# A change to a kernel

A Trainium2 kernel in Tile. Each change is traced through the code before it is run; then its result is given, and at the end why.

## The inputs

From the reference program:

~~~python
D_MODEL = 1024
BATCH = 1
SEQ = 1024
DEPTH = 1
MEM_LEN = 256
EPS = 1e-6
CHUNK = 64
SSD_D_INNER = D_MODEL
SSD_HEAD_DIM = 64
SSD_HEADS = SSD_D_INNER // SSD_HEAD_DIM
SSD_GROUPS = 2
SSD_STATE = 128
SSD_CONV = 4
SSD_CONV_CH = SSD_D_INNER + 2 * SSD_GROUPS * SSD_STATE
DT_MIN = 1e-3
DT_MAX = 1e-1
GLA_HEADS = 4
GLA_DK = D_MODEL // 2
GLA_DV = D_MODEL
GLA_HEAD_K = GLA_DK // GLA_HEADS
GLA_HEAD_V = GLA_DV // GLA_HEADS
GLA_GATE_RANK = 16
GLA_TAU = 16.0
XATTN_HEADS = 4
XATTN_HEAD_DIM = D_MODEL // XATTN_HEADS
D_FF = -((-8 * D_MODEL) // (3 * 256)) * 256
IN_SIZES = (SSD_D_INNER, SSD_CONV_CH, SSD_HEADS,
            GLA_DK, GLA_DK, GLA_DV, GLA_DV, GLA_GATE_RANK,
            D_MODEL, D_MODEL)
IN_WIDTH = sum(IN_SIZES)
kernel_name = "hybrid_ssd_gla_gated_merge_block"
~~~

The reference program's inputs, by name, type and shape:

~~~text
x: float32 [1, 1024, 1024]
mem: float32 [1, 256, 1024]
norm_mix: float32 [1, 1024]
w_in: float32 [1, 1024, 7712]
ssd_conv_w: float32 [1, 4, 1, 1536]
ssd_conv_b: float32 [1, 1536]
ssd_dt_bias: float32 [1, 16]
ssd_A_log: float32 [1, 16]
ssd_D: float32 [1, 16]
ssd_norm: float32 [1, 1024]
gla_w_a2: float32 [1, 16, 512]
gla_b_a: float32 [1, 512]
gla_norm: float32 [1, 256]
w_up_ssd: float32 [1, 1024, 1024]
w_up_gla: float32 [1, 1024, 1024]
w_o: float32 [1, 1024, 1024]
norm_xattn: float32 [1, 1024]
norm_mem: float32 [1, 1024]
w_xq: float32 [1, 1024, 1024]
w_xkv: float32 [1, 1024, 2048]
w_xo: float32 [1, 1024, 1024]
norm_ffn: float32 [1, 1024]
w_ffn_in: float32 [1, 1024, 5632]
w_ffn_out: float32 [1, 2816, 1024]
norm_final: float32 [1024]
~~~

## The kernel

This version passes the check below. Parts that the changes do not touch are left out, as marked.

~~~python
import math
from contextlib import ExitStack
import concourse.bass as bass
import concourse.tile as tile
from concourse import mybir
from concourse._compat import with_exitstack
from concourse.masks import make_identity
F32 = mybir.dt.float32
F32R = mybir.dt.float32r
I32 = mybir.dt.int32
AF = mybir.ActivationFunctionType
ALU = mybir.AluOpType
AX = mybir.AxisListType
P = 128
TOK = 1024
D = 1024
NB = D // P
HALF = TOK // 2
MEM = 256
EPS = 1e-6
Z0, XBC0, DT0, Q0, K0, V0, R0, A0, GS0, GG0 = 0, 1024, 2560, 2576, 3088, 3600, 4624, 5648, 5664, 6688
D_FF = 2816
KP = D_FF // 256
CH = 128
NCH = TOK // CH
NH = 16
GH = 8
TAU = 16.0
XSC = 256 ** -0.5
QSC = 128 ** -0.5
PRIO = 1000
AHEAD = 200
CHAIN = ("B11", "B21", "T1", "B22", "T2", "T3", "T4")
SPACED = ("B11", "T2", "T1", "B21", "T3", "B22", "T4")
class Tensor:
    def __init__(s, e, now):
        s.e, s.now = e, now
    def matmul(s, o, x, y, **kw):
        s.now[0] += math.prod(y.shape[1:]) / 2400 * (1 if y.dtype == F32R else 4)
        return s.e.matmul(o, x, y, **kw)
    def transpose(s, o, x, i):
        s.now[0] += x.shape[0] / 600
        return s.e.transpose(o, x, i)
class Meter:
    def __init__(s, e, now, fixed, each):
        s.e, s.now, s.fixed, s.each, s.t = e, now, fixed, each, 0.0
    def after(s, ap):
        return max(s.t, s.now[0]) + s.fixed + s.each * math.prod(ap.shape[1:])
    def __getattr__(s, name):
        f = getattr(s.e, name)
        def call(*a, **kw):
            s.t = s.after(kw["out"] if "out" in kw else a[0])
            return f(*a, **kw)
        return call
@with_exitstack
def block_kernel(ctx: ExitStack, tc: tile.TileContext, t: dict, out: bass.AP):
    nc = tc.nc
    now = [0.0]
    PE, ACT, SP = Tensor(nc.tensor, now), nc.scalar, nc.sync
    DVE, POOL = Meter(nc.vector, now, 0.06, 1.04e-3), Meter(nc.gpsimd, now, 0.08, 2.25e-3)
    def either(ap, slack=0.0):
        return POOL if POOL.after(ap) - slack < DVE.after(ap) else DVE
    def pool(name, bufs=1, space=None, stack=None):
        kw = {"reuse_waits": "tile"} if space is None else {"space": space}
        return (stack or ctx).enter_context(tc.tile_pool(name=name, bufs=bufs, **kw))
# ... lines 66 to 69 left out
    def dram(name, *shape):
        return dr.tile(list(shape), F32, name=name, tag=name)
# ... lines 72 to 74 left out
    xbc_d = dram("xbc_d", 1536, TOK)
    sz_d = dram("sz_d", D, TOK)
    q_d = dram("q_d", 512, TOK)
    k_d = dram("k_d", 512, TOK)
# ... lines 79 to 90 left out
    def acc():
        return ps.tile([P, 512], F32, name="acc", tag="acc", bufs=4)
    def bank(dt=F32):
        return ps.tile([P, 512], dt, name="bank", tag="bank", bufs=4)
# ... lines 95 to 98 left out
    ALL = slice(0, HALF)
    half = lambda j: slice(j * HALF, (j + 1) * HALF)
    opst, auxst = ExitStack(), ExitStack()
    slots = {}
    def open_slots(key, n, stack):
        slots[key] = (pool(f"sl{len(slots)}{key}", n, stack=stack), n)
    def slot(key, shape=(P, 2, TOK), dt=F32, name="sl"):
        pl, n = slots[key]
        return pl.tile(list(shape), dt, name=name, tag="sl", bufs=n)
# ... lines 108 to 114 left out
    rbc = vp.tile([P, TOK], F32, name="rbc")
# ... lines 116 to 120 left out
    ident = cp.tile([P, P], F32, name="ident")
    make_identity(nc, ident)
    triu = cp.tile([P, P], F32, name="triu")
    ones = cp.tile([P, P], F32, name="ones")
# ... lines 125 to 127 left out
    mhalf = cp.tile([P, 8], F32, name="mhalf")
    POOL.memset(mhalf, -0.5)
    gcol, at = {}, 0
    cols = cp.tile([P, 2, 112], F32, name="cols")
    def load_rows(which, aps):
        rows = stg.tile([P, P], F32, name="rows", tag="rows", bufs=2)
# ... lines 134 to 139 left out
        def turn():
            p = bank()
            PE.transpose(p[:, :at], rows[:at, :], ident[:at, :at])
            DVE.tensor_copy(cols[:, which, :at], p[:, :at])
        return turn
    turn_first = load_rows(0, (("norm_mem", t["norm_mem"]), ("norm_mix", t["norm_mix"])))
    def col(name, i=0):
        which, at = gcol[name]
        return cols[:, which, at + i:at + i + 1]
    dcol = cp.tile([P, NB], F32, name="dcol")
    dtb = cp.tile([P, NH], F32, name="dtb")
    alog = cp.tile([P, NH], F32, name="alog")
    dd = cp.tile([P, NH], F32, name="dd")
    def late_constants():
        SP.dma_start(dd, t["ssd_D"].partition_broadcast(P))
        SP.dma_start(dtb, t["ssd_dt_bias"].partition_broadcast(P))
        SP.dma_start(alog, t["ssd_A_log"].partition_broadcast(P))
    def rsqrt(o, v, scale):
        DVE.tensor_scalar(o, v, scale, EPS, ALU.mult, ALU.add)
        POOL.tensor_tensor(o, o, mhalf[:, :o.shape[1]], ALU.pow)
    diag = [cp.tile([P, P], F32, name=f"diag{i}") for i in range(2)]
    def spread(p, r, n):
        for c in range(n):
            d = diag[c % 2]
            DVE.tensor_scalar(d, ident, r[:, c:c + 1], None, ALU.mult)
            PE.matmul(p[:, c * P:(c + 1) * P], ones, d, start=True, stop=True)
    def split(src, hi, lo, e=None):
        ACT.activation(hi, src, AF.Copy)
        sub(e or DVE, lo, src, hi)
    def wring():
        return [wp.tile([P, 640], F32R, name=n, tag=n, bufs=3)[:, :528] for n in ("whi", "wlo")]
    class Operands:
        PLAN = {"B11": (((0, 0),), (0, 0), None),
# ... lines 173 to 178 left out
        def __init__(s, hb, kh, first=None, key="op", swap=0, last_key=None, order=None):
            s.B, s.kh, s.key, s.done, s.swap = {}, kh, key, 0, swap
            s.order = order or tuple(s.PLAN)
            s.last_key = last_key or key
            s.steps = s.build(hb, kh, first or (lambda *a: None))
        def upto(s, n):
            while s.done < min(n, 7 * s.kh):
                next(s.steps)
                s.done += 1
        def __getitem__(s, name):
            s.upto((s.order.index(name) + 1) * s.kh)
            return s.B[name]
        def build(s, hb, kh, first):
            blk = hb if callable(hb) else lambda: hb
            for name in s.order:
                new, of, comb = s.PLAN[name]
                o = s.B[name] = [slot(s.last_key if name == "T4" else s.key, (P, kh, HALF), F32R, name=name + x) for x in "hl"]
                for k in range(kh):
                    q = lambda ij: blk()[ij[0] * kh + k][:, half(ij[1] ^ s.swap)]
                    for ij in new:
                        first(ij[0] * kh + k, ij[1] ^ s.swap, q(ij))
# ... lines 200 to 203 left out
    class Unit:
        BANK = {"B11": "x", "B21": "x", "T1": "w", "B22": "w", "T2": "y", "T3": "y", "T4": "y"}
        def __init__(s, W, row0, c0, kh=4, post=None, key="aux", okey=None, side=None):
            s.W, s.row0, s.c0, s.kh, s.post, s.key, s.okey, s.side = W, row0, c0, kh, post, key, okey or key, side or key
            s.raw = s.S1 = s.S2 = None
        def load(s):
            if s.raw is None:
                s.raw = slot(s.key, (P, 2 * s.kh, 256), name="raw")
                SP.dma_start(s.raw, s.W[s.row0:s.row0 + 256 * s.kh, s.c0:s.c0 + 256].rearrange("(k p) c -> p k c", p=P))
        def a(s, i, j):
            return s.raw[:, j * s.kh:(j + 1) * s.kh, i * P:(i + 1) * P]
        def left(s, name):
            A11, A12, A21, A22 = s.a(0, 0), s.a(0, 1), s.a(1, 0), s.a(1, 1)
            e = either(A11, 2.0)
            if name in ("T1", "T2") and s.S1 is None:
                s.S1 = sums[s.side].tile([P, s.kh, P], F32, name="sa", tag="sa", bufs=2)
                add(e, s.S1, A21, A22)
            if name in ("T2", "B22") and s.S2 is None:
                s.S2 = sums[s.side].tile([P, s.kh, P], F32, name="sa", tag="sa", bufs=2)
# ... lines 223 to 228 left out
        def out(s):
            s.o = slot(s.okey, name="o")
        def q(s, i, j):
            return s.o[:, i, half(j)]
        def fin(s, i, j):
            if s.post:
                posts[(s, i, j)] = None
        def step(s, name, B, cs=ALL, again=False):
# ... lines 237 to 278 left out
        def done(s, name, cs=ALL):
            ij = {"B21": (0, 0), "T3": (1, 1), "T4": (1, 0)}.get(name)
            if name in ("B22", "T2"):
                ij = (0, 1) if s.u else None
                s.u = True
            if ij and cs == ALL:
                s.fin(ij[0], ij[1] ^ s.swap)
    class PartUnit(Unit):
        def __init__(s, base, *a, **kw):
            super().__init__(*a, **kw)
            s.base = base
# ... lines 290 to 304 left out
    def settle(*key):
        k = key if key else next(iter(posts), None)
        if k in posts:
            del posts[k]
            u, i, j = k
            u.post(i, j, u.q(i, j))
    def settle_all():
        while posts:
            settle()
    def settled(us):
        return lambda k, j, ap: settle(us[k // 2], k % 2, j)
    def group(units, B, then=(), nxt=None, frm=6, products=7):
# ... lines 317 to 334 left out
        for u in then:
            u.load()
    def run(main, *rest, prio=0):
        owed = [0.0] * len(rest)
        for _ in main:
            for i, (g, rate) in enumerate(rest):
                owed[i] += rate
                while owed[i] >= 1.0:
                    owed[i] -= 1.0
                    with tc.high_priority(offset=prio):
                        next(g, None)
    def chain(gs):
        for g in gs:
            yield from g
    def drain(g):
        for _ in g:
            pass
    def singles(units, B, then=()):
        for u, nxt in zip(units, list(units[1:]) + [None]):
            yield from group([u], B, [nxt] if nxt else then)
    def store_rows(dst, func=None):
        def mk(base):
            def post(i, j, ap):
                if func is not None:
                    ACT.activation(ap, ap, func)
                SP.dma_start(dst[base + i * P:base + (i + 1) * P, half(j)], ap)
            return post
        return mk
    def w_in_units(c0, n, mk):
        return [Unit(t["w_in"], 0, c0 + 256 * u, post=mk(256 * u)) for u in range(n)]
    class Stats:
        def __init__(s, pl, tag="sq", bufs=1):
            s.pl, s.tag, s.bufs = pl, tag, bufs
            s.sum = pl.tile([P, TOK], F32, name="ssum", tag="ssum", bufs=1)
            s.r = cp.tile([P, NCH], F32, name="rstd", tag="rstd", bufs=2)
            s.n = [0, 0]
        def take(s, j, ap, cs=ALL):
            dst = s.sum[:, half(j)][:, cs]
            if s.n[j] == 0:
                ACT.activation(dst, ap, AF.Square)
            else:
                q = s.pl.tile([P, HALF], F32, name="sq", tag=s.tag, bufs=s.bufs)[:, cs]
                ACT.activation(q, ap, AF.Square)
                add(either(q), dst, dst, q)
            s.n[j] += 1
        def close(s, j, cs=range(4)):
            p = bank()
            for c in cs:
                PE.matmul(p[:, c:c + 1], s.sum[:, (4 * j + c) * P:(4 * j + c + 1) * P], ones[:, :1], start=True, stop=True)
            rsqrt(s.r[:, 4 * j + cs[0]:4 * j + cs[-1] + 1], p[:, cs[0]:cs[-1] + 1], 1.0 / D)
        def rows(s, j):
            p = bank()
            spread(p, s.r[:, 4 * j:4 * j + 4], 4)
            ACT.activation(s.sum[:, half(j)], p, AF.Copy)
    xt = [slot("op", name="xt") for _ in range(4)]
    kv_raw, kv_bank = {}, [acc]
    def load_kv_w(c0):
        kv_raw[c0] = slot("op", (P, NB, 256), name="raw")
        SP.dma_start(kv_raw[c0], t["w_xkv"][:, c0:c0 + 256].rearrange("(k p) c -> p k c", p=P))
    def load_x(a):
        SP.dma_start(xt[a], t["x"][a * 256:(a + 1) * 256, :].rearrange("(a p) d -> p a d", p=P))
# ... lines 396 to 403 left out
    turn_rest = load_rows(1, (("norm_xattn", t["norm_xattn"]), ("norm_ffn", t["norm_ffn"]),
                              ("ssd_norm", t["ssd_norm"]), ("conv_b", t["ssd_conv_b"]), ("conv_w", t["ssd_conv_w"]),
                              ("b_a", t["gla_b_a"]), ("gla_norm", t["gla_norm"])))
    hs = [slot("aux", name="hs") for _ in range(4)]
    blocks = lambda ss: [b[:, i] for b in ss for i in range(2)]
    hb = blocks(hs)
    xr = cp.tile([P, NCH], F32, name="xr")
    mss = cp.tile([P, 2], F32, name="mss")
# ... lines 412 to 416 left out
    for k in range(NB):
        p = bank()
        for a in range(2):
            PE.transpose(p[:, a * P:(a + 1) * P], mt[:, a, k * P:(k + 1) * P], ident)
        ACT.activation(mh[:, k], p[:, :MEM], AF.Copy, scale=col("norm_mem", k))
        DVE.scalar_tensor_tensor(ml[:, k], p[:, :MEM], col("norm_mem", k), mh[:, k], ALU.mult, ALU.subtract)
    for a in range(2):
        ACT.activation(msq, wide(mt[:, a]), AF.Square, accum_out=mss[:, a:a + 1])
    rsqrt(mss, mss, 1.0 / D)
    mbc = ep.tile([P, MEM], F32, name="mbc")
    def kv_unit(c0):
# ... lines 428 to 450 left out
        s = stg.tile([P, 2, 256], F32, name="kvs", tag="st")
        for i in range(2):
            if c0 < D:
                mul(DVE, s[:, i], pa[i][:, :256], mbc)
            else:
                ACT.activation(s[:, i], pa[i][:, :256], AF.Copy, scale=mss[:, i:i + 1])
        if c0 < D:
            SP.dma_start(kT_d[c0:c0 + 256, :].rearrange("(i p) m -> p i m", p=P), s)
        else:
            SP.dma_start(vm_d[:, c0 - D:c0 - D + 256].rearrange("(i p) c -> p i c", p=P), s)
    def x_steps():
# ... lines 462 to 465 left out
        for j in range(2):
# ... lines 467 to 471 left out
            spread(p, xr[:, 4 * j:4 * j + 4], 4)
            ACT.activation(rbc[:, half(j)], p, AF.Copy)
            yield
            for k in range(NB):
# ... lines 476 to 478 left out
                for a in range(4):
                    c = 4 * j + a
                    PE.transpose(p[:, a * P:(a + 1) * P], xt[c // 2][:, c % 2, k * P:(k + 1) * P], ident)
                DVE.scalar_tensor_tensor(hb[k][:, half(j)], p, col("norm_mix", k), rbc[:, half(j)], ALU.mult, ALU.mult)
                ACT.activation(xs[:, k % 4], p, AF.Copy)
                if k % 4 == 3:
                    SP.dma_start(xT_d[(k - 3) * P:(k + 1) * P, half(j)].rearrange("(k p) s -> p k s", p=P), xs)
                yield
    B = Operands(hb, 4)
    w_in = t["w_in"]
    dt_t = ep.tile([P, NCH, NH], F32, name="dt_t")
    a1_t = ep.tile([P, NCH, NH], F32, name="a1_t")
    HW = 264
    vraw = {}
    def load_v(pr):
        if pr not in vraw:
            rr = vraw[pr] = [vp.tile([P, 4, 2 * HW], F32, name="vraw", tag=f"vraw{h}") for h in range(2)]
            for i in range(2):
                v0 = V0 + 512 * pr + 256 * i
                a0 = (DT0, A0)[pr] + 8 * i
                for h in range(2):
                    for c0, n, o in ((v0, 256, i * HW), (a0, 8, i * HW + 256)):
                        SP.dma_start(rr[h][:, :, o:o + n],
                                     w_in[512 * h:512 * h + 512, c0:c0 + n].rearrange("(k p) c -> p k c", p=P))
        return vraw[pr]
    def v_steps():
        for pr in range(2):
# ... lines 506 to 508 left out
            s = {ij: vp.tile([P, 4, HW], F32, name="vq", tag=f"vq{ij[0]}{ij[1]}") for ij in
                 ((0, 0), (0, 1), (1, 0), (1, 1))}
            small = (dt_t, a1_t)[pr]
            def vfin(i, j, ap):
                SP.dma_start(v_d[half(j), 512 * pr + 256 * i:512 * pr + 256 * i + 256]
                             .rearrange("(a p) c -> p a c", p=P), ap[:, :, :256])
                POOL.tensor_copy(small[:, 4 * j:4 * j + 4, 8 * i:8 * i + 8], ap[:, :, 256:])
            sa = vp.tile([P, 4, HW], F32, name="vsa", tag="vsa")
# ... lines 517 to 560 left out
    load_v(0)
    for n in range(12):
        next(kvg)
        if n > 1:
            for _ in range(3 if n < 6 else 2):
                next(xg, None)
        if n > 5:
            B.upto(n - 5)
    drain(xg)
    turn_rest()
    vg = v_steps()
    kv_bank[0] = bank
    run(vg, (kvg, 1.2))
    late_constants()
    st0.close()
    st1.close()
    st2 = ExitStack()
    gp = pool("gprep", 1, stack=st2)
    cs = ep.tile([P, P], F32, name="cs")
    dec = ep.tile([P, P], F32, name="dec")
    ec = ep.tile([P, P], F32, name="ec")
    dtv = ep.tile([P, NCH, NH], F32, name="dtv")
    ebm = ep.tile([P, 4, NCH], F32, name="ebm")
    ebl = ep.tile([P, 4, NCH], F32, name="ebl")
    ewl = ep.tile([P, 4, NCH], F32, name="ewl")
    def conv(u, unit):
        cv = cvp.tile([P, 2, TOK], F32, name="cv", tag="cv", bufs=2)
        for i in range(2):
            b = 2 * u + i
            row, c = unit.o[:, i], cv[:, i]
            tap = lambda m: col("conv_w", m * 12 + b)
            ACT.activation(c, row, AF.Identity, scale=tap(3), bias=col("conv_b", b))
            for m in range(3):
                s_ = 3 - m
                DVE.scalar_tensor_tensor(c[:, s_:], row[:, :TOK - s_], tap(m), c[:, s_:], ALU.mult, ALU.add)
                yield
            ACT.activation(c, c, AF.Silu)
            SP.dma_start(xbc_d[b * P:(b + 1) * P, :], c)
    def ssd_prep():
        bc = lambda r_: r_.unsqueeze(1).to_broadcast([P, NCH, NH])
        xb, e, l, q = (gp.tile([P, NCH, NH], F32, name=n, tag=n) for n in ("xb", "ex", "ln", "po"))
        m = gp.tile([P, NCH, NH], I32, name="pm", tag="pm")
        add(DVE, xb, dt_t, bc(dtb))
        ACT.activation(e, xb, AF.Abs)
        ACT.activation(e, e, AF.Exp, scale=-1.0)
        ACT.activation(l, e, AF.Ln, bias=1.0)
        DVE.tensor_scalar(q, e, -0.25, 1.0 / 3.0, ALU.mult, ALU.add)
        mul(DVE, q, q, e)
        DVE.tensor_scalar(q, q, -1.0, 0.5, ALU.mult, ALU.add)
        mul(DVE, q, q, e)
        DVE.tensor_scalar(q, q, -1.0, 1.0, ALU.mult, ALU.add)
        mul(DVE, q, q, e)
        DVE.tensor_scalar(m, e, 0.02, None, ALU.is_lt)
        DVE.copy_predicated(l, m, q)
        DVE.scalar_tensor_tensor(dtv, xb, 0.0, l, ALU.max, ALU.add)
        ea = gp.tile([P, NH], F32, name="ea", tag="ea")
        ACT.activation(ea, alog, AF.Exp)
        a = gp.tile([P, NCH, NH], F32, name="adt", tag="adt")
        DVE.scalar_tensor_tensor(a, dtv, -1.0, bc(ea), ALU.mult, ALU.mult)
        for i in range(2):
            POOL.tensor_copy(dcol[i * 64:(i + 1) * 64], dd[i * 64:(i + 1) * 64].rearrange("p (j a) -> p a j", a=2)[:, i])
        af = a.rearrange("p c h -> p (c h)")
        yield
        p1, p2, p3 = bank(), bank(), bank()
        PE.matmul(p1[:, :P], triu, af, start=True, stop=True)
        PE.matmul(p2[:, :P], af, triu, start=True, stop=True)
        PE.matmul(p3[:, :P], ones, af, start=True, stop=True)
        ct = gp.tile([P, P], F32, name="ct", tag="ct")
        DVE.tensor_copy(ct, p2[:, :P])
        SP.dma_start(cs_d, ct)
        DVE.tensor_copy(cs, p1[:, :P])
        sub(DVE, dec, p3[:, :P], cs)
        ACT.activation(dec, dec, AF.Exp)
        ACT.activation(ec, p3[:, :P], AF.Exp)
        yield
    def gla_prep():
        w3, wa2 = (gp.tile([48, 512], d, name=n, tag=n) for n, d in (("w3", F32), ("wa2", F32R)))
        for i in range(3):
            SP.dma_start(w3[16 * i:16 * i + 16], t["gla_w_a2"])
        ACT.activation(wa2, w3, AF.Copy)
        sub(DVE, wa2[32:48], w3[32:48], wa2[32:48])
        a3 = gp.tile([P, NCH, 48], F32R, name="a3", tag="a3")
        ACT.activation(a3[:, :, 0:16], a1_t, AF.Copy)
        ACT.activation(a3[:, :, 32:48], a1_t, AF.Copy)
        sub(DVE, a3[:, :, 16:32], a1_t, a3[:, :, 0:16])
        idr = gp.tile([P, P], F32R, name="idr", tag="idr")
        ACT.activation(idr, ident, AF.Copy)
        a1T = gp.tile([48, TOK], F32R, name="a1T", tag="a1T")
        keep = gp.tile([P, TOK], F32, name="keep", tag="keep")
        POOL.memset(keep, 1.0)
        for c in range(NCH):
            POOL.memset(keep[:, c * CH:c * CH + 1], 0.0)
        for j in range(2):
            p = bank()
            for a in range(4):
                PE.matmul(p[:48, a * P:(a + 1) * P], a3[:, 4 * j + a, :], idr, start=True, stop=True)
            DVE.tensor_copy(a1T[:, j * HALF:(j + 1) * HALF], p[:48, :])
        yield
        x_ = gp.tile([P, 4, TOK], F32, name="gx", tag="gx")
        y_ = gp.tile([P, 4, TOK], F32, name="gy", tag="gy")
        pairs = [slice(h, h + 2) for h in range(0, 4, 2)]
        for h in range(4):
            for j in range(2):
                p = bank()
                PE.matmul(p, wa2[:, h * P:(h + 1) * P], a1T[:, half(j)], start=True, stop=True)
                ACT.activation(x_[:, h, half(j)], p, AF.Identity, bias=col("b_a", h))
            ACT.activation(y_[:, h], x_[:, h], AF.Abs)
            if h % 2:
                yield
        for h in pairs:
            ACT.activation(y_[:, h], y_[:, h], AF.Exp, scale=-1.0)
            yield
        for h in pairs:
            ACT.activation(y_[:, h], y_[:, h], AF.Ln, bias=1.0)
            yield
        for h in range(4):
            x, y = x_[:, h], y_[:, h]
            DVE.scalar_tensor_tensor(x, x, 0.0, y, ALU.min, ALU.subtract)
            DVE.tensor_tensor_scan(y, keep, x, 0.0, ALU.mult, ALU.add)
            yv, xv = (v.rearrange("p (c s) -> p c s", s=CH) for v in (y, x))
            bm, bl = yv[:, :, CH // 2 - 1:CH // 2], yv[:, :, CH - 1:CH]
            sub(DVE, xv, yv, bm.to_broadcast([P, NCH, CH]))
            SP.dma_start(bd_d[h * P:(h + 1) * P, :], x)
            POOL.tensor_copy(ebm[:, h], bm.rearrange("p c o -> p (c o)"))
            POOL.tensor_copy(ebl[:, h], bl.rearrange("p c o -> p (c o)"))
            POOL.tensor_copy(ewl[:, h], xv[:, :, CH - 1:CH].rearrange("p c o -> p (c o)"))
            yield
        for e in (ebm, ebl, ewl):
            ACT.activation(e, e, AF.Exp, scale=1.0 / TAU)
        yield
    xu = [Unit(w_in, 0, XBC0 + 256 * u) for u in range(6)]
    zu = w_in_units(Z0, 4, store_rows(sz_d, AF.Silu))
    ru = w_in_units(R0, 4, store_rows(sr_d))
    qk = w_in_units(Q0, 2, store_rows(q_d)) + w_in_units(K0, 2, store_rows(k_d))
    gs = w_in_units(GS0, 4, store_rows(gs_d))
    gg = w_in_units(GG0, 4, store_rows(gg_d))
    prep = chain([ssd_prep(), gla_prep()])
    run(singles(zu, B, xu[:1]), (prep, .3))
    drain(prep)
    st2.close()
    st2 = ExitStack()
    cvp = pool("conv", 1, stack=st2)
    pend = iter(())
    for u in range(6):
        run(group([xu[u]], B, (xu + ru)[u + 1:u + 2]), (pend, 1.0))
        drain(pend)
        pend = conv(u, xu[u])
    drain(pend)
    st2.close()
    st3 = ExitStack()
    sp_ = pool("ssd", 1, stack=st3)
    state = [sp_.tile([P, GH, 64], F32, name=f"state{g}", tag=f"state{g}") for g in range(2)]
    for g in range(2):
        POOL.memset(state[g], 0.0)
    dt_h = dtv.rearrange("p c h -> p (c h)")
    class SSD:
        def __init__(s, c, g):
            s.c, s.g, s.tk, s.i0 = c, g, slice(c * CH, (c + 1) * CH), c * NH + g * GH
        def heads(s, v, n):
            return v[:, s.i0:s.i0 + GH].unsqueeze(2).to_broadcast([P, GH, n])
        def load(s):
            g, tk = s.g, s.tk
            s.L = sp_.tile([P, 8, CH], F32, name="xz", tag="xz", bufs=3)
            SP.dma_start(s.L[:, 0:4], xbc_d[g * 512:(g + 1) * 512, tk].rearrange("(k p) s -> p k s", p=P))
            s.BC = sp_.tile([P, 2, CH], F32, name="bc", tag="bc", bufs=2)
            for i in range(2):
                r0 = 1024 + i * 256 + g * P
                SP.dma_start(s.BC[:, i], xbc_d[r0:r0 + P, tk])
            s.csb = sp_.tile([P, GH, CH], F32, name="csb", tag="csb", bufs=2)
            SP.dma_start(s.csb.rearrange("p h s -> p (h s)"),
                         cs_d[s.i0:s.i0 + GH, :].rearrange("h s -> (h s)").partition_broadcast(P))
            SP.dma_start(s.L[:, 4:8], sz_d[g * 512:(g + 1) * 512, tk].rearrange("(k p) s -> p k s", p=P))
        def lay(s):
            p = bank()
            PE.matmul(p[:, :P], s.BC[:, 0], s.BC[:, 1], start=True, stop=True)
            PE.transpose(p[:, P:2 * P], s.BC[:, 0], ident)
            s.cbm = sp_.tile([P, CH], F32, name="cbm", tag="cbm", bufs=2)
            mul(DVE, s.cbm, p[:, :P], triu)
            s.bt = sp_.tile([P, P], F32, name="bt", tag="bt", bufs=2)
# ... lines 740 to 743 left out
            s.xd = sp_.tile([P, GH, 64], F32, name="xd", tag="xd", bufs=2)
            mul(DVE, s.xd, p.rearrange("p (h d) -> p h d", d=64), s.heads(dt_h, 64))
        def decay(s):
            s.e = sp_.tile([P, GH, CH], F32, name="e", tag="e", bufs=2)
            for h in range(GH):
                ACT.activation(s.e[:, h], s.csb[:, h], AF.Relu, bias=cs[:, s.i0 + h:s.i0 + h + 1], scale=-1.0)
            ACT.activation(s.e, s.e, AF.Exp, scale=-1.0)
            ACT.activation(s.csb, s.csb, AF.Exp)
            s.xc = sp_.tile([P, GH, 64], F32, name="xc", tag="xc", bufs=1)
            mul(POOL, s.xc, s.xd, s.heads(dec, 64))
            mul(DVE, s.csb, s.csb, s.BC[:, 1].unsqueeze(1).to_broadcast([P, GH, CH]))
            mul(DVE, s.e, s.e, s.cbm.unsqueeze(1).to_broadcast([P, GH, CH]))
# ... lines 756 to 770 left out
        def gate(s):
            s.y = sp_.tile([P, 4, CH], F32, name="y", tag="y", bufs=3)
            for k in range(4):
                DVE.scalar_tensor_tensor(s.y[:, k], s.L[:, k], dcol[:, s.g * 4 + k:s.g * 4 + k + 1],
                                         s.py[:, k * P:(k + 1) * P], ALU.mult, ALU.add)
            mul(POOL, s.y, s.y, s.L[:, 4:8])
            sq = sp_.tile([P, 4, CH], F32, name="sq", tag="sq", bufs=1)
            ACT.activation(sq, s.y, AF.Square)
            s.rd = sp_.tile([P, CH], F32, name="rd", tag="rd", bufs=2)
            add(DVE, sq[:, 0:2], sq[:, 0:2], sq[:, 2:4])
            add(DVE, s.rd, sq[:, 0], sq[:, 1])
        def stat(s):
            p = bank()
            PE.matmul(p[:, :1], s.rd, ones[:, :1], start=True, stop=True)
            s.rs = sp_.tile([P, 1], F32, name="rs", tag="rs", bufs=2)
            rsqrt(s.rs, p[:, :1], 1.0 / 512)
        def norm(s):
            p = bank()
            spread(p, s.rs, 1)
            mul(DVE, s.y, s.y, p[:, :P].unsqueeze(1).to_broadcast([P, 4, CH]))
            SP.dma_start(ys_d[s.g * 512:(s.g + 1) * 512, s.tk].rearrange("(k p) s -> p k s", p=P), s.y)
# ... lines 792 to 821 left out
    ssd = ssd_steps()
    run(singles(ru + qk + gs[:1], B, gs[1:2]), (ssd, 16 * 4 / 63), prio=PRIO)
    drain(ssd)
    st3.close()
    st4 = ExitStack()
    gl = pool("gla", 1, stack=st4)
    S = gl.tile([P, 4, 256], F32, name="S", tag="S")
    POOL.memset(S, 0.0)
    attm = [gl.tile([P, 4, CH], F32, name=f"attm{i}", tag=f"attm{i}") for i in range(2)]
# ... lines 831 to 833 left out
    class GLA:
        def __init__(s, c):
            s.c, s.tk = c, slice(c * CH, (c + 1) * CH)
        def load_qk(s):
            s.qk = gl.tile([P, 8, CH], F32, name="qk", tag="qk", bufs=3)
            for i, d in enumerate((q_d, k_d)):
                SP.dma_start(s.qk[:, 4 * i:4 * i + 4], d[:, s.tk].rearrange("(k p) s -> p k s", p=P))
        def load(s):
            tk = s.tk
            s.bd = gl.tile([P, 4, CH], F32, name="bd", tag="bd", bufs=2)
            SP.dma_start(s.bd, bd_d[:, tk].rearrange("(k p) s -> p k s", p=P))
            s.v = gl.tile([P, D], F32, name="v", tag="v", bufs=2)
            SP.dma_start(s.v, v_d[tk, :])
        def decay(s):
            e = gl.tile([P, 4, CH], F32, name="e", tag="e", bufs=1)
            ACT.activation(e, s.bd, AF.Exp, scale=1.0 / TAU)
            DVE.scalar_tensor_tensor(s.qk[:, 0:4], s.qk[:, 0:4], QSC, e, ALU.mult, ALU.mult)
            ACT.activation(s.bd, s.bd, AF.Exp, scale=-1.0 / TAU)
            mul(DVE, s.qk[:, 4:8], s.qk[:, 4:8], s.bd)
        def attend(s):
            pa, pk = bank(), bank()
            for h in range(4):
                PE.matmul(pa[:, h * P:(h + 1) * P], s.qk[:, 4 + h], s.qk[:, h], start=True, stop=True)
                PE.transpose(pk[:, h * P:(h + 1) * P], s.qk[:, 4 + h], ident)
            s.kt = gl.tile([P, 512], F32, name="kt", tag="kt", bufs=1)
            ACT.activation(s.kt, pk, AF.Copy)
            s.am = attm[s.c % 2]
            DVE.copy_predicated(s.am, tri_i.unsqueeze(1).to_broadcast([P, 4, CH]), pa.rearrange("p (h s) -> p h s", s=CH))
        def start(s):
            s.sm = gl.tile([P, 4, 256], F32, name="sm", tag="sm", bufs=1)
            for h in range(4):
                DVE.tensor_scalar(s.sm[:, h], S[:, h], ebm[:, h, s.c:s.c + 1], None, ALU.mult)
        def scan(s):
            c = s.c
            for h2 in range(2):
                pu = bank()
                for h in (2 * h2, 2 * h2 + 1):
                    PE.matmul(pu[:, (h % 2) * 256:(h % 2) * 256 + 256], s.kt[:, h * P:(h + 1) * P],
                              s.v[:, h * 256:(h + 1) * 256], start=True, stop=True)
                for h in (2 * h2, 2 * h2 + 1):
                    DVE.tensor_scalar(S[:, h], S[:, h], ebl[:, h, c:c + 1], None, ALU.mult)
                    DVE.scalar_tensor_tensor(S[:, h], pu[:, (h % 2) * 256:(h % 2) * 256 + 256], ewl[:, h, c:c + 1],
                                             S[:, h], ALU.mult, ALU.add)
        def out(s):
# ... lines 878 to 882 left out
            s.o = gl.tile([P, 4, 256], F32, name="o", tag="o", bufs=1)
            ss = gl.tile([P, 4], F32, name="ss", tag="ss", bufs=2)
# ... lines 885 to 887 left out
            for h in range(4):
                ACT.activation(s.o[:, h], ov(h), AF.Copy, scale=ss[:, h:h + 1])
        def norm(s):
            for a in range(2):
                p = bank()
                for b in range(4):
                    k = 2 * b + a
                    PE.transpose(p[:, b * P:(b + 1) * P], s.o[:, k // 2, (k % 2) * P:(k % 2) * P + P], ident)
                ACT.activation(s.qk.rearrange("p (b a) s -> p a b s", a=2)[:, a], p.rearrange("p (b s) -> p b s", s=CH),
                               AF.Copy)
            SP.dma_start(yg_d[:, s.tk].rearrange("(k p) s -> p k s", p=P), s.qk)
# ... lines 899 to 930 left out
    gla = gla_steps()
    run(singles(gs[1:] + gg[:3], B, gg[3:]), (gla, 8 * 5 / 36), prio=PRIO)
    drain(gla)
    st4.close()
# ... lines 935 to 939 left out
    def load_blocks(src, row0, n, key="m"):
        r = []
        for k in range(n // 2):
            b = slot(key, name="in")
            SP.dma_start(b, src[row0 + 2 * k * P:row0 + (2 * k + 2) * P, :].rearrange("(i p) s -> p i s", p=P))
            r.append(b)
        return r
    def quad(src, base, i, j):
        q = rp.tile([P, HALF], F32, name="ga", tag="ga")
        SP.dma_start(q, src[base + i * P:base + (i + 1) * P, half(j)])
        return q
    HOME = ("aux", "aux", "m", "m")
    JS = (0, 1)
    class Left:
        def __init__(s, mats):
            s.seq, s.raw, s.w, s.ring = [(W, u) for W in mats for u in range(4)], [], [], []
        def load(s, n):
            while len(s.raw) < min(n, len(s.seq)):
                W, u = s.seq[len(s.raw)]
                r = slot("aux", (P, NB, 256), name="raw")
                SP.dma_start(r, W[:, 256 * u:256 * u + 256].rearrange("(k p) c -> p k c", p=P))
                s.raw.append(r)
        def upto(s, n):
            while len(s.w) < min(n, 2 * len(s.seq)):
                u, i = divmod(len(s.w), 2)
                s.load(u + 1)
                if len(s.w) < 2:
                    s.ring.append(slot("m", (P, 2, NB, P), F32R, name="wd"))
                w = s.ring[len(s.w) % 2]
                with ahead():
                    split(s.raw[u][:, :, i * P:(i + 1) * P], w[:, 0], w[:, 1])
                s.w.append(w)
                if i:
                    s.load(u + 3)
        def __getitem__(s, n):
            s.upto(n + 2)
            return s.w[n]
    left = Left((t["w_up_ssd"], t["w_up_gla"], t["w_o"], t["w_xq"], t["w_xo"]))
    def paired(keys):
        return [(lambda k=k: slot(k, (P, 2, TOK), F32R, name="hl")) for k in keys]
    def hl(slots_, k):
        if callable(slots_[k]):
            slots_[k] = slots_[k]()
        return slots_[k]
    def into(slots_, k, j, src, e=None):
        x = hl(slots_, k)
        split(src, x[:, 0, half(j)], x[:, 1, half(j)], e)
    def dense(no, ins, post, pre=lambda o, j: None, js=JS):
        todo = [(o, j) for o in range(NB) for j in (js if o + 1 < NB else js[::-1])]
        got = [pre(*x) for x in todo[:2]]
        for n, (o, j) in enumerate(todo):
# ... lines 991 to 996 left out
            for k in range(NB):
                for a, b in ((0, 0), (0, 1), (1, 0)):
                    PE.matmul(p, w[:, a, k], ins[k][:, b, half(j)], start=m == 0, stop=m == 3 * NB - 1)
                    m += 1
            with ahead():
                post(o, j, p, cur)
            yield
    EVEN, ODD = ("op",) * 8, ("op",) * 6 + ("aux",) * 2
    i_ys, i_yg, i_wo, i_xq, i_q, i_xo = (paired(x) for x in (EVEN, ODD, EVEN, ODD, EVEN, EVEN))
    def fetch(src, dst, gain=None):
        for k in range(NB):
            x = hl(dst, k)
            raw = x[:, 1].bitcast(F32)
            SP.dma_start(raw, src[k * P:(k + 1) * P, :])
            if gain:
                ACT.activation(x[:, 0], raw, AF.Copy, scale=col(gain, k))
                DVE.scalar_tensor_tensor(x[:, 1], raw, col(gain, k), x[:, 0], ALU.mult, ALU.subtract)
            else:
                ACT.activation(x[:, 0], raw, AF.Copy)
                sub(DVE, x[:, 1], raw, x[:, 0])
            yield
    def fetch_gated(src, gate_src, dst):
        for k in range(NB):
            x = hl(dst, k)
            raw = x[:, 1].bitcast(F32)
            SP.dma_start(raw, src[k * P:(k + 1) * P, :])
            for j in range(2):
                g = quad(gate_src, k * P, 0, j)
                ACT.activation(g, g, AF.Silu)
                DVE.scalar_tensor_tensor(g, raw[:, half(j)], col("gla_norm", k % 2), g, ALU.mult, ALU.mult)
                split(g, x[:, 0, half(j)], x[:, 1, half(j)])
                yield
    get_ys = fetch(ys_d, i_ys, "ssd_norm")
    for n, _ in enumerate(group(gg[3:], B)):
# ... lines 1031 to 1034 left out
        if n == 4:
            left.upto(1)
    settle_all()
    sums["m"] = pool("sa2", 2, stack=st5)
    s1 = Stats(rp)
    def presum():
        r = slot("m", (P, 2, D), name="pre")
        for k in range(KP):
            SP.dma_start(r, t["w_ffn_out"][256 * k:256 * k + 256, :].rearrange("(j p) c -> p j c", p=P))
            yield
            a = lambda i, j: r[:, j, half(i)]
            s1_ = sums["m"].tile([P, HALF], F32, name="sa", tag="sa", bufs=2)
            put = lambda n, ap: SP.dma_start(down_d[(n * KP + k) * P:(n * KP + k + 1) * P, :], ap)
# ... lines 1048 to 1059 left out
    def quad_of(src):
        return lambda o, j: quad(src, o * P, 0, j)
# ... lines 1062 to 1064 left out
    def gate(src, o, j):
        n = NB * (src is gg_d) + o
        while len(got_g) < min(n + 3, len(todo_g)):
            x = len(got_g)
            d, r = todo_g[x]
            if x % 5 < 2:
                got_g.append([gates[:, x % 5, half(i)] for i in range(2)])
                SP.dma_start(gates[:, x % 5], d[r * P:(r + 1) * P, :])
            else:
                got_g.append([y[:, :HALF].bitcast(F32) for y in wring()])
                for i in range(2):
                    SP.dma_start(got_g[-1][i], d[r * P:(r + 1) * P, half(i)])
        return got_g[n][j]
    def gated(g, p):
        ACT.activation(g, g, AF.Tanh, scale=0.5)
        DVE.scalar_tensor_tensor(g, g, 1.0, p, ALU.add, ALU.mult)
    def post_ys(o, j, p, g):
        gated(g, p)
        SP.dma_start(ysg_d[o * P:(o + 1) * P, half(j)], g)
    def post_yg(o, j, p, gy):
        g, y = gy
        gated(g, p)
        add(either(g), g, g, y)
        into(i_wo, o, j, g)
    def residual(store, stats, gain, put, scale=1.0):
        def post(o, j, p, q):
            DVE.scalar_tensor_tensor(q, p, scale, q, ALU.mult, ALU.add)
            SP.dma_start(store[o * P:(o + 1) * P, half(j)], q)
            put(o, j, q, col(gain, o))
            stats.take(j, q)
        return post
    def put_xq(o, j, q, g):
        x = hl(i_xq, o)
        h, l = x[:, 0, half(j)], x[:, 1, half(j)]
        ACT.activation(h, q, AF.Copy, scale=g)
        DVE.scalar_tensor_tensor(l, q, g, h, ALU.mult, ALU.subtract)
    def waiting(g, n):
        for _ in range(n):
            yield
        for _ in g:
            yield
    early = presum()
    run(dense(0, i_ys, post_ys, lambda o, j: gate(gs_d, o, j)), (fetch_gated(yg_d, sr_d, i_yg), 1.0), (waiting(early, 12), 1.0))
    run(dense(1, i_yg, post_yg, lambda o, j: (gate(gg_d, o, j), quad(ysg_d, o * P, 0, j))), (early, 1.1))
    run(dense(2, i_wo, residual(h1_d, s1, "norm_xattn", put_xq, 0.5), quad_of(xT_d)), (early, 1.1))
    kv = []
    def load_kv(h):
        es = [rp.tile([P, 2, 256], F32, name="ga", tag="ga") for _ in range(2)]
        h_ = slot("m" if h < 3 else "op", (P, 2, 4, 256), F32R, name="kvhl")
        SP.dma_start(es[0], kT_d[h * 256:(h + 1) * 256, :].rearrange("(i p) m -> p i m", p=P))
        SP.dma_start(es[1], vm_d[:, h * 256:(h + 1) * 256].rearrange("(i p) c -> p i c", p=P))
        for i in range(2):
            split(es[i], h_[:, 0, 2 * i:2 * i + 2], h_[:, 1, 2 * i:2 * i + 2])
        kv.append(h_)
    xsc = cp.tile([P, NCH], F32, name="xsc")
    def xq_side():
        for _ in range(2):
            yield
        s1.close(0)
        s1.close(1)
        DVE.tensor_scalar(xsc, s1.r, XSC, None, ALU.mult)
        yield
    run(dense(3, i_xq, lambda o, j, p, g: into(i_q, o, j, p)), (xq_side(), 1.0), (early, 1.0))
    drain(early)
    load_kv(0)
    u_xo_stats = Stats(rp)
    class Att:
        def __init__(s, h, j):
            s.h, s.j = h, j
        def score(s, a2):
            kvh, kvl = kv[s.h][:, 0], kv[s.h][:, 1]
            q = [i_q[2 * s.h + i][:, :, half(s.j)] for i in range(2)]
            if s.j == 1 and a2 == 0:
                pe[s.h] = slot("aux", (P, 2, 4, 256), name="pe")
            s.e = pe[s.h][:, s.j]
            p = acc()
            for a in range(2):
                o = p[:, a * 256:(a + 1) * 256]
                c = slice((2 * a2 + a) * P, (2 * a2 + a + 1) * P)
                m = 0
                for i in range(2):
# ... lines 1146 to 1149 left out
            mx = cp.tile([P, 2], F32, name="mx", tag="mx", bufs=3)
# ... lines 1151 to 1153 left out
            sm = cp.tile([P, 2], F32, name="sm", tag="sm", bufs=3)
            for a in range(2):
                ACT.activation(s.e[:, 2 * a2 + a], pv[:, a], AF.Exp, bias=mx[:, a:a + 1],
                               scale=xsc[:, c0 + a:c0 + a + 1], accum_out=sm[:, a:a + 1])
            DVE.reciprocal(sm, sm)
            for a in range(2):
                DVE.tensor_scalar(s.e[:, 2 * a2 + a], s.e[:, 2 * a2 + a], sm[:, a:a + 1], None, ALU.mult)
        def turn(s, a2):
            if a2 == 0:
                s.pT = [bank(), bank()]
            for a in range(2):
                c = 2 * a2 + a
                for i in range(2):
                    PE.transpose(s.pT[i][:, c * P:(c + 1) * P], s.e[:, c, i * P:(i + 1) * P], ident)
            if a2 == 1:
                s.p = slot("aux", (P, 2, 2, HALF), F32R, name="phl")
                for i in range(2):
                    split(s.pT[i], s.p[:, 0, i], s.p[:, 1, i])
        def value(s):
            kvh, kvl, ph, pl_ = kv[s.h][:, 0], kv[s.h][:, 1], s.p[:, 0], s.p[:, 1]
            for i in range(2):
                p = bank()
                m = 0
                for b in range(2):
                    for x, y in ((kvh, ph), (kvl, ph), (kvh, pl_)):
                        PE.matmul(p, x[:, 2 + b, i * P:(i + 1) * P], y[:, b], start=m == 0, stop=m == 5)
                        m += 1
                into(i_xo, 2 * s.h + i, s.j, p)
# ... lines 1182 to 1201 left out
    for u in range(D_FF // 256):
        def gpost(i, j, ap):
            mul(either(ap), ap, ap, rbc2[:, half(j)])
            ACT.activation(ap, ap, AF.Silu)
            mul(either(ap), ap, ap, rbc2[:, half(j)])
        gate = Unit(t["w_ffn_in"], 0, 256 * u, post=gpost, key="aux")
        up = Unit(t["w_ffn_in"], 0, D_FF + 256 * u, key="m")
# ... lines 1209 to 1212 left out
            def put(name, src):
                r0 = (CHAIN.index(name) * KP + u) * P
                SP.dma_start(act_d[r0:r0 + P, :], src)
                did.add((u, name))
# ... lines 1217 to 1234 left out
    def put_xo(o, j, q, g):
        ACT.activation(b_xo[o][:, half(j)], q, AF.Copy, scale=g)
    B = Operands(b_xo, 4, order=("B11", "T1", "B21", "B22", "T2", "T3", "T4"))
    for n, _ in enumerate(dense(4, i_xo, residual(h2_d, u_xo_stats, "norm_ffn", put_xo), quad_of(h1_d), js=(1, 0))):
# ... lines 1239 to 1260 left out
    gains = [rp.tile([P, HALF], F32, name="ga", tag="ga") for _ in range(2)]
    for i in range(2):
        SP.dma_start(gains[i], t["norm_final"][half(i)].partition_broadcast(P))
    f_o = []
    fq = lambda u, i, j: f_o[u][:, i, half(j)]
    LEFT = {"B11": (0, 0), "B21": (0, 1), "T1": 0, "B22": 3, "T2": 1, "T3": 2, "T4": (1, 1)}
    todo = [(n, k, min(2, KP - k)) for n in range(7) for k in range(0, KP, 2)]
    raws, ops = [], []
    def stream(n_raw, n_ops):
        while len(raws) < min(n_raw, len(todo)):
# ... lines 1271 to 1273 left out
            if isinstance(src, tuple):
                i, j = src
                w = t["w_ffn_out"][256 * k:256 * (k + kn), half(i)].rearrange("(k j p) c -> j p k c", j=2, p=P)[j]
            else:
                w = down_d[(src * KP + k) * P:(src * KP + k + kn) * P, :].rearrange("(k p) c -> p k c", p=P)
# ... lines 1279 to 1290 left out
    fposts = []
    def fpost(u, i, j, pairs=(0, 1)):
        if j not in yt:
            yt[j] = [slot("op", name="yt") for _ in range(2)]
        k = 4 * i + u
        ap = fq(u, i, j)
        cs = slice(pairs[0] * 256, (pairs[-1] + 1) * 256)
        s3.take(j, ap[:, cs], cs)
        p = bank()
# ... lines 1300 to 1305 left out
    def finish(j, cs=range(4)):
        s3.close(j, cs)
        for c in cs:
            o = yt[j][c // 2][:, c % 2]
            r = s3.r[:, 4 * j + c:4 * j + c + 1]
            if c % 2:
                ACT.activation(o, o, AF.Copy, scale=r)
            else:
                DVE.tensor_scalar(o, o, r, None, ALU.mult)
            SP.dma_start(out[(4 * j + c) * P:(4 * j + c + 1) * P, :], o)
    def h2(u, i, j):
        return quad(h2_d, i * HALF + u * P, 0, j)
    def fold(u, i, j):
        q = fq(u, i, j)
        h = h2(u, i, j)
        add(either(q), q, q, h)
# ... lines 1322 to 1345 left out
    def some(n, name):
        due = [x for x in fposts if x[0] is fold or name not in ("T1", "B22")][:n]
        for x in due:
            fposts.remove(x)
            x[0](*x[1])
    def piece(x, k0, kn, p, u, fresh, cs=ALL):
        w, b = x
        for k in range(kn):
            for m, (a, c) in enumerate(((0, 0), (0, 1), (1, 0))):
                PE.matmul(p[:, cs], w[:, a, k, u * P:(u + 1) * P], b[:, c, k, cs], start=fresh and k0 + k + m == 0,
                          stop=k0 + k == KP - 1 and m == 2, skip_group_check=True)
# ... lines 1357 to 1400 left out
_INS = ['x', 'mem', 'norm_mix', 'w_in', 'ssd_conv_w', 'ssd_conv_b', 'ssd_dt_bias', 'ssd_A_log', 'ssd_D', 'ssd_norm',
        'gla_w_a2', 'gla_b_a', 'gla_norm', 'w_up_ssd', 'w_up_gla', 'w_o', 'norm_xattn', 'norm_mem', 'w_xq', 'w_xkv',
        'w_xo', 'norm_ffn', 'w_ffn_in', 'w_ffn_out', 'norm_final']
_FLAT = {'norm_mix', 'ssd_conv_w', 'ssd_conv_b', 'ssd_dt_bias', 'ssd_A_log', 'ssd_D', 'ssd_norm', 'gla_b_a', 'gla_norm',
         'norm_xattn', 'norm_mem', 'norm_ffn', 'norm_final'}
def kernel(**inputs):
# ... lines 1407 to 1411 left out
    for name in _INS:
# ... lines 1413 to 1415 left out
        args[name] = nc.dram_tensor(f"in_{name}_dram", a.shape, mybir.dt.from_np(a.dtype), kind="ExternalInput").ap()
    out = nc.dram_tensor("out_0_dram", (TOK, D), F32, kind="ExternalOutput").ap()
# ... lines 1418 to 1422 left out
~~~

## The check

Each version is built for the chip and then run in the instruction-level simulator with its race detector on. The run must end, and the outputs must be finite and agree with the reference within bounds. A version can fail by a data race, a semaphore race, a deadlock, NaN or inf, wrong values, a read of memory that it has not written, or a refusal by the build. The simulator fills memory that was never written with NaN and refuses most reads of bytes that still belong to an earlier tile. Tile gives a tile its slot at its first write; tiles of one tag take their slots in the order in which the code first writes them, while other ready work may be reordered; a deadlock over slots is found when the kernel is built.

## Change 1, to the kernel above

~~~diff
--- before.py
+++ after.py
@@ -585,6 +585,9 @@
     ewl = ep.tile([P, 4, NCH], F32, name="ewl")
     def conv(u, unit):
         cv = cvp.tile([P, 2, TOK], F32, name="cv", tag="cv", bufs=2)
+        if u < 4:
+            z = cvp.tile([P, 2, TOK], F32, name="zr", tag="zr", bufs=2)
+            SP.dma_start(z, sz_d[u * 256:(u + 1) * 256, :].rearrange("(i p) s -> p i s", p=P))
         for i in range(2):
             b = 2 * u + i
             row, c = unit.o[:, i], cv[:, i]
@@ -596,10 +599,14 @@
                 yield
             ACT.activation(c, c, AF.Silu)
             SP.dma_start(xbc_d[b * P:(b + 1) * P, :], c)
+            if u < 4:
+                ACT.activation(z[:, i], z[:, i], AF.Silu)
+                SP.dma_start(sz_d[b * P:(b + 1) * P, :], z[:, i])
     def ssd_prep():
         bc = lambda r_: r_.unsqueeze(1).to_broadcast([P, NCH, NH])
         xb, e, l, q = (gp.tile([P, NCH, NH], F32, name=n, tag=n) for n in ("xb", "ex", "ln", "po"))
         m = gp.tile([P, NCH, NH], I32, name="pm", tag="pm")
+        ACT.preload_act_table_set("natural_log_exp_and_others")
         add(DVE, xb, dt_t, bc(dtb))
         ACT.activation(e, xb, AF.Abs)
         ACT.activation(e, e, AF.Exp, scale=-1.0)
@@ -656,27 +663,20 @@
                 PE.matmul(p[:48, a * P:(a + 1) * P], a3[:, 4 * j + a, :], idr, start=True, stop=True)
             DVE.tensor_copy(a1T[:, j * HALF:(j + 1) * HALF], p[:48, :])
         yield
-        x_ = gp.tile([P, 4, TOK], F32, name="gx", tag="gx")
-        y_ = gp.tile([P, 4, TOK], F32, name="gy", tag="gy")
-        pairs = [slice(h, h + 2) for h in range(0, 4, 2)]
         for h in range(4):
+            x, y = (gp.tile([P, TOK], F32, name=n, tag=n, bufs=2) for n in ("gx", "gy"))
             for j in range(2):
                 p = bank()
                 PE.matmul(p, wa2[:, h * P:(h + 1) * P], a1T[:, half(j)], start=True, stop=True)
-                ACT.activation(x_[:, h, half(j)], p, AF.Identity, bias=col("b_a", h))
-            ACT.activation(y_[:, h], x_[:, h], AF.Abs)
-            if h % 2:
-                yield
-        for h in pairs:
-            ACT.activation(y_[:, h], y_[:, h], AF.Exp, scale=-1.0)
-            yield
-        for h in pairs:
-            ACT.activation(y_[:, h], y_[:, h], AF.Ln, bias=1.0)
-            yield
-        for h in range(4):
-            x, y = x_[:, h], y_[:, h]
+                ACT.activation(x[:, half(j)], p, AF.Identity, bias=col("b_a", h))
+            ACT.activation(y, x, AF.Abs)
+            yield
+            ACT.activation(y, y, AF.Exp, scale=-1.0)
+            ACT.activation(y, y, AF.Ln, bias=1.0)
+            yield
             DVE.scalar_tensor_tensor(x, x, 0.0, y, ALU.min, ALU.subtract)
             DVE.tensor_tensor_scan(y, keep, x, 0.0, ALU.mult, ALU.add)
+            yield
             yv, xv = (v.rearrange("p (c s) -> p c s", s=CH) for v in (y, x))
             bm, bl = yv[:, :, CH // 2 - 1:CH // 2], yv[:, :, CH - 1:CH]
             sub(DVE, xv, yv, bm.to_broadcast([P, NCH, CH]))
@@ -689,14 +689,15 @@
             ACT.activation(e, e, AF.Exp, scale=1.0 / TAU)
         yield
     xu = [Unit(w_in, 0, XBC0 + 256 * u) for u in range(6)]
-    zu = w_in_units(Z0, 4, store_rows(sz_d, AF.Silu))
+    zu = w_in_units(Z0, 4, store_rows(sz_d))
     ru = w_in_units(R0, 4, store_rows(sr_d))
     qk = w_in_units(Q0, 2, store_rows(q_d)) + w_in_units(K0, 2, store_rows(k_d))
     gs = w_in_units(GS0, 4, store_rows(gs_d))
     gg = w_in_units(GG0, 4, store_rows(gg_d))
     prep = chain([ssd_prep(), gla_prep()])
-    run(singles(zu, B, xu[:1]), (prep, .3))
+    run(singles(zu, B, xu[:1]), (prep, .75))
     drain(prep)
+    settle_all()
     st2.close()
     st2 = ExitStack()
     cvp = pool("conv", 1, stack=st2)
~~~

### Trace

1. The hunks, in order.
   - `conv`, first hunk: for `u < 4`, a new tile `zr` ([P, 2, TOK] F32, 8 KiB per partition, bufs=2) from `cvp`, loaded from `sz_d` rows 256u to 256u+255.
   - `conv`, second hunk: `Silu` in place on `z[:, i]`, then a store to `sz_d` rows 128b to 128b+127.
   - `ssd_prep`: `ACT.preload_act_table_set("natural_log_exp_and_others")` at its start.
   - `gla_prep`: the two [P, 4, TOK] tiles become per-head [P, TOK] tiles, tags `gx` and `gy`, bufs=2. Exp and Ln follow Abs per head, and there are more yields.
   - `zu`: `store_rows(sz_d)` without its function.
   - The `run` rate goes from .3 to .75, and `settle_all()` is added after `drain(prep)`.

2. Who writes `sz_d` before `conv` reads it? `Unit.fin` only puts a key in `posts`, and the store is issued by `settle`. Four units with two `i` and two `j` give 16 quadrants of [128, 512], which cover 1024 rows by 1024 columns. `zu[3]` may finish its last quadrants with posts still owed. `settle_all()` runs `while posts: settle()` before `pend = conv(0, xu[0])`, so every store precedes every `z` load in code order. The body of `group` is partly left out, but `singles` exhausts it, and `done` calls `fin` for each quadrant. Without the new line, conv(0) would still start only in the group of `xu[1]`. With it, no stale or unwritten row remains in code order.

3. Is that code order also the order on the chip? By the Trainium skill's DMA page, two DMAs on one queue are not ordered and need the completion semaphore. `sz_d` comes from `dram`, which is `dr.tile(...)`, so it is a tile whose accesses are tracked and semaphored like the `xbc_d` and `q_d` round trips. The raw values reach DRAM first, then the load follows. That orders read after write.

4. Does the write-back meet its own load? For u=0 the load covers rows 0–255. i=0 applies Silu to `z[:, 0]` and stores rows 0–127; i=1 stores rows 128–255. Each store reads bytes that Silu wrote, and Silu reads bytes the load landed, so load, ACT and store form a chain, and the write into the rows comes after the read of them. u=2 covers 512–767 with b=4, 5; u=3 covers 768–1023 with b=6, 7, so 7·128 = 896 is the last start. u=4 and 5 skip both branches, so `z` is never named unbound. The pattern `(i p) s -> p i s` puts row 256u+128i+p at `z[p, i]`, which matches b = 2u+i. The indices agree.

5. Is Silu applied exactly once, and before `SSD.load`? The old `post` did it in place on the quadrant; now `func` is None and `conv` does it for all eight blocks. `conv` has six yields with rate 1.0 over one group, and `drain(pend)` follows each group, so the tail after the last yield also runs. conv(3) is drained after group `xu[4]`. `SSD.load` reads `s.L[:, 4:8]` from `sz_d` only after `st2.close()` and `ssd_steps()`. The value is the same fp32 Silu of the same number.

6. Can the `zr` slots deadlock? First writes go z(0), z(1), z(2), z(3). z(2) takes the slot of z(0), whose last readers are the stores in conv(0), issued before conv(1) starts. `cv` rotates the same way. The SP queue sees the z load wait for stores from earlier `zu` units only, and never for something behind it. No cycle forms.

7. Space for `cvp`: 16 KiB for `cv` plus 16 KiB for `zr` is 32 KiB. It stands where `gprep` stood. The old `gprep` held `gx` and `gy` at 16 KiB each, `keep` and `a1T` at 4 KiB each, and `w3` and `wa2` at 2 KiB each, so over 44 KiB fitted beside the same surrounding pools. The new `gprep` drops 16 KiB. Both peaks stay below one that was built.

8. Per-head `gx` and `gy`: does h=2 overwrite h=0 too soon? For h=0 the readers include the scan, `sub`, the `bd_d` store from `x`, and the `ebm`, `ebl` and `ewl` copies. `bm` and `bl` view `y`, and `ewl` views `xv`. All are issued before the yield that ends h=0, so h=2's first writes, Identity's of `x` and Abs's of `y`, wait for them through the slots. Both halves of `x` are written (j=0, 1) before Abs reads all 1024 columns. `y` is fully written by Abs, then Exp, Ln, and the scan. The scan overwrites `y` only after `scalar_tensor_tensor` has read it. No use of `x_`, `y_` or `pairs` remains in the printed function.

9. Same-engine neighbours: Abs, Exp and Ln on ACT are now back to back on the same tile, each reading the previous output. Tile tracks these read-after-write pairs on one engine and emits the waits. The removed pair loops had only such tracked dependencies, so no hand-made wait went with them.

10. The prep interleave: `ssd_prep` has 2 yields and `gla_prep` 1 + 16 + 1 = 18, so 20 steps. Four units of about seven products give 28 trips, and 28 × .75 = 21. The final `drain(prep)` covers any remainder. Does it shift PSUM use into a deadlock? Step 2, with `p1`, `p2` and `p3`, now falls at trip 3 instead of 7. These three banks are filled and evacuated within one step, and each later head step holds one [P, 512] bank at a time. How `Unit.step` holds its banks is left out. The printed `bank` and `acc` tags are separate, four each, and the SSD and GLA phases interleave multi-bank steps with units as well. Nothing printed makes a cycle, though the hidden lines leave some doubt.

11. The table preload: are the following functions in that set? By the Trainium skill's ScalarE page, `natural_log_exp_and_others` has exp and ln, and cheap functions such as abs, copy and identity are in every set. Silu needs another set, but it has moved into `conv`; the same page says a pass places a load before each activation that needs one. Whether the builder method takes this name is not shown in the diff, and the Trainium skill does not say. The call touches no tile, so it adds no race.

12. Handing `gprep` memory to `conv`: the z load is a DMA into bytes that prep tiles held. `st2.close()` comes after `drain(prep)`, and the tracked slot release makes the new first write wait for the old readers, ACT, DVE and the `bd_d` store among them. It closes the same way as the first write of `cv`.

13. Weighing. No certain fault was found. The riskiest new access is the `z` load from `sz_d`, closed by `settle_all()` before the conv loop together with tracking of the DRAM tile. Remaining doubt lies in the preload call's acceptance by the build and in bank holding inside the omitted `step`. The forecast is a pass.

Verdict before the run: it passes the check (chance of passing: 87 in 100).

### Result

The version passed the check.

## Why change 1 passed

A near version produced NaN or inf:

~~~text
NonfiniteError: sz_d_70 has 65536 nan elements, 25%
~~~

From that version to this one:

~~~diff
--- before.py
+++ after.py
@@ -698,4 +698,5 @@
     run(singles(zu, B, xu[:1]), (prep, .75))
     drain(prep)
+    settle_all()
     st2.close()
     st2 = ExitStack()
~~~

The rule comes from the code and the message. `Unit.fin` only records `posts[(s, i, j)] = None`, and the store to `sz_d` is traced when `settle` calls `u.post`. Finishing the `zu` units therefore does not by itself write all of their rows. The `z` load in `conv` reads 256 rows of `sz_d` back much sooner than `SSD.load` does. The `xu` units have no `post`, so `fin` adds nothing to `posts` for them. The added `settle_all()` runs `while posts: settle()` after `drain(prep)` and before any `conv`, so all 16 quadrant stores precede every load in code order. Tile then orders each load after those stores.

The near version differs only by lacking that line. Its message fits: 65536 elements is one [128, 512] quadrant, and 25% of 262144 is exactly one 256 by 1024 `z` load. One store was still owed when its rows were read. Tile cannot order a read after a write that the code has not yet traced, so the load took NaN from unwritten DRAM. The quadrant is likely one of `zu[3]`, read in `conv(3)`; the message does not name it, and where `group` settles posts is left out. The same deferred store stands in the starting kernel, where `sz_d` is first read in `SSD.load`. No NaN arose there.

On a chip. No chip run of this version is shown, and a pass in the simulator leaves that open.

The trace in hindsight. The forecast was right. Step 2 decided it: stores wait in `posts`, and `settle_all()` empties them before the first load. Its remark that "conv(0) would still start only in the group of `xu[1]`" is true but gives no protection, as the near run shows.

Step 6 is false in "wait for stores from earlier `zu` units only": the load of z(2) also waits for the stores of z(0), whose slot it takes, and the first loads wait for the readers of the closed `gprep` memory. Still no cycle follows. Step 9 is loose in "back to back": a `yield` stands between Abs and Exp, so other ACT work may be traced between them, and only Exp and Ln are adjacent in the code. The dependencies are tracked either way.

The result settles the doubts of steps 10 and 11: the build took the preload call, and no bank deadlock arose. Step 10 rested on left-out lines of `step` and `group`.

To carry over. When a change reads a DRAM buffer back earlier than before, and its stores are deferred through a list of owed posts, check that every owed store of the rows it reads is issued in code order before the read. Finishing the producing units is not enough.
